# A change to a kernel

A Trainium2 kernel in raw Bass. Each change is traced through the code before it is run; then its result is given, and at the end why.

## The inputs

From the reference program:

~~~python
D_MODEL = 1024
BATCH = 1
SEQ = 1024
DEPTH = 1
GRID_W = 64
CTX_LEN = 256
EPS = 1e-6
HG_HEADS = 4
HG_DIM = 128
HG_WIDTH = HG_HEADS * HG_DIM
CHUNK = 32
ATT_HEADS = 8
ATT_KV_HEADS = 2
HEAD_DIM = 64
ATT_WIDTH = ATT_HEADS * HEAD_DIM
KV_WIDTH = ATT_KV_HEADS * HEAD_DIM
WINDOW = 128
BLOCK = 128
ROPE_THETA = 10000.0
D_FF = ((8 * D_MODEL + 3 * 256 - 1) // (3 * 256)) * 256
CTX_COLS = 3 * HG_WIDTH + 2 * KV_WIDTH
IN_COLS = CTX_COLS + 2 * HG_WIDTH + ATT_WIDTH + 2 * D_MODEL
_first_inputs = first_inputs
_narrow_inputs = first_inputs
N_GROUPS = 4
GROUP_W = D_MODEL // N_GROUPS
MIX_W = N_GROUPS * GROUP_W
SSD_HEAD_DIM = 64
SSD_HEADS = GROUP_W // SSD_HEAD_DIM
SSD_BC_GROUPS = 2
SSD_STATE = 128
SSD_CONV = 3
SSD_CHUNK = 128
SSD_XBC = GROUP_W + 2 * SSD_BC_GROUPS * SSD_STATE
SSD_IN = GROUP_W + SSD_XBC + 2 * SSD_HEADS
NA_HEAD_DIM = 64
NA_HEADS = GROUP_W // NA_HEAD_DIM
NA_KH = 8
NA_KW = 16
NA_QB = 16
NA_KSPAN = 32
NA_IN = 3 * GROUP_W
ML_HEAD_DIM = 64
def setup_inputs(seed=0):
    out = dict(first_inputs(seed))
    for name, value in second_inputs(seed + 1).items():
        if name != "x":
            out[name + "_2"] = value
    return out
def setup_inputs(seed=0):
    import zlib
    import numpy as np
    out = dict(_drawn_inputs(seed))
    spreads = {}
    factors = {'ctx': 3.575,
     'hgrn_lb_logits': 3.073,
     'q_norm_w': 8.0,
     'k_norm_w': 8.0,
     'attn_sinks': 5.25}
    for name, (base, spread) in spreads.items():
        noise = np.random.default_rng([zlib.crc32(name.encode()), seed]).standard_normal(out[name].shape)
        drawn = base * np.exp(spread * noise) if base else spread * noise
        out[name] = jnp.asarray(drawn.astype(out[name].dtype))
    for name, factor in factors.items():
        out[name] = (out[name] * factor).astype(out[name].dtype)
    return out
~~~

## The kernel

This version passes the check below. Parts that the changes do not touch are left out, as marked.

~~~python
import math
from contextlib import ExitStack
import numpy as np
import concourse.bass as bass
from concourse import mybir
F32 = mybir.dt.float32
F32R = mybir.dt.float32r
I32 = mybir.dt.int32
ALU = mybir.AluOpType
ACT = mybir.ActivationFunctionType
AX = mybir.AxisListType
P = 128
D = 1024
KT = D // P
T = 1024
TC = 256
TA = TC + T
HALF = 512
# ... lines 19 to 21 left out
BIG = 1e30
# ... lines 23 to 48 left out
M_V = 46720
M_V_END = M_V + 40 * P
# ... lines 51 to 60 left out
        self.e, self.sem, self.n = e, sem, 0
# ... lines 62 to 84 left out
        self.sem, self.base = sem, base
    def wait(self, e, n):
        e.wait_ge(self.sem, self.base + n)
# ... lines 88 to 98 left out
        self.big, self.at, self.end = big, at, end
# ... lines 100 to 123 left out
        for _ in rest:
# ... lines 125 to 128 left out
class Program:
# ... lines 130 to 144 left out
        self.ps = ctx.enter_context(nc.psum_tensor("banks", [P, 8, HALF], F32))
# ... lines 146 to 160 left out
        self.ps_full = self.sem("bank_full")
        self.ps_free = self.sem("bank_read")
# ... lines 163 to 168 left out
        self.ident = m(P)
# ... lines 170 to 177 left out
        self.eps = m(1)
# ... lines 179 to 184 left out
        self.h1 = Mem(self.big, M_H, M_END)(KT, TA)
# ... lines 186 to 192 left out
        self.gated = self.plain("quad_gated", M_H + 1024, 4 * HALF)(4, HALF)
        at = {n: M_F + 4096 + 2048 * i for i, n in enumerate((
            "b11_low", "b21_low", "b11_high", "b21_high", "b11", "b21", "b12", "t2", "b22", "t3", "b22_high", "b12_high", "b12_low", "b22_low"))}
# ... lines 196 to 222 left out
    def rounded(self, name, at, n=KT * T):
# ... lines 224 to 229 left out
    def sem(self, name):
        return self.ctx.enter_context(self.nc.semaphore(name))
    def col(self, name, i=0, n=1, parts=P):
        at = PP[name][0] + i
        return self.pp[0:parts, at:at + n]
    def param(self, name, parts=P):
        at, w = PP[name]
# ... lines 237 to 244 left out
        for engine in ("tensor", "scalar", "vector"):
# ... lines 246 to 262 left out
    def shared_sem(self, name, count):
        name = SAME_SEMAPHORE.get(name, name)
        if name not in self.shared:
            self.shared[name] = [self.sem(name), 0]
        sem, base = self.shared[name]
        self.shared[name][1] += count
        return Signal(sem, base)
    def together(self, name, n, scalar=None, scalar_after=None, **parts):
# ... lines 271 to 274 left out
        for engine in ("sync", "tensor", "gpsimd", "vector", "scalar"):
            todo = [s[engine] for s in last if engine in s]
            if engine == "scalar":
                todo = [v for v in [scalar] + todo + [scalar_after] if v]
# ... lines 279 to 292 left out
    def achain(self, e):
        if self._a is None:
            self._a = Chain(e, self.ach)
        return self._a
# ... lines 297 to 311 left out
    def bank_free(self, e, f):
        if f >= 8:
            e.wait_ge(self.ps_free, f - 7)
def linear_fm(pg, name, w, ktiles, act, n_tiles, spans, evac, engine, per_group=2, first=None):
    ng = n_tiles // per_group
    f0 = pg.fill
    fills = per_group * len(spans)
# ... lines 319 to 322 left out
    width = ktiles * per_group * P
# ... lines 324 to 339 left out
    def tensor(e):
        def body(i):
            for u in range(un):
                g = g0 + u
                e.wait_ge(pg.w_ready[g % 2], 16 * (g // 2 + 1) + i * (8 * un))
                slot = pg.slots[g % 2]
# ... lines 346 to 370 left out
    pg.stage(name=name, sync=sync, tensor=tensor, **{engine: read})
def linear_tm(pg, name, w, act, tiles, cols, evac, engine):
    ng = w.shape[0]
    f0 = pg.fill
# ... lines 375 to 379 left out
    def tensor(e):
        for g in range(ng):
            slot = pg.weights(e, g0 + g)
# ... lines 383 to 397 left out
    pg.stage(name=name, sync=sync, tensor=tensor, **{engine: read})
# ... lines 399 to 407 left out
        self.squared, self.added = pg.shared_sem("norm_squares", 2 * KT), pg.shared_sem("norm_added", 2 * KT - 2)
# ... lines 409 to 420 left out
        (_, s), a = self.order[i], self.adds_below(i)
# ... lines 422 to 430 left out
class Roots:
    def __init__(self, pg, squares, rs):
        self.pg, self.squares, self.rs = pg, squares, rs
        self.ms, self.rt = pg.shared_sem("norm_sums", 2), pg.shared_sem("norm_roots", 2)
        squares.roots = self
    def sum(self, e, s, bank):
        self.squares.summed(e, s)
        e.matmul(bank, self.pg.ones, self.squares.sums[:, s, :], start=True, stop=True).then_inc(self.ms.sem, 1)
# ... lines 439 to 441 left out
        self.pg.achain(e)(e.activation(v, bank, ACT.Ln, bias=self.pg.eps[:, 0:1], scale=1.0 / D))
        e.activation(v, v, ACT.Exp, scale=-0.5).then_inc(self.rt.sem, 1)
class SplitNorm:
    def __init__(self, pg, scale, shift, high, low, y, rs=None, kept=None):
        self.pg, self.scale, self.shift, self.high, self.low, self.y, self.kept = pg, scale, shift, high, low, y, kept
# ... lines 447 to 456 left out
    def take_high(self, e, s):
        for k in range(KT):
            self.scaled.wait(e, KT * s + k + 1)
            e.activation(self.high[:, k, self.half(s)], self.y[:, k, self.half(s)], ACT.Identity,
                         bias=self.shift(k)).then_inc(self.rounded.sem, 1)
# ... lines 462 to 475 left out
def linear_split(pg, name, w, evac, act=None, first=None):
    (HH, HL), (SH, SL) = pg.h_parts, pg.w_parts
    NG, fills = 4, 4
    f0 = pg.fill
# ... lines 480 to 487 left out
    pg.squares = squares = Squares(pg, [(2 * (i // fills) + t, s) for i, (t, s) in enumerate(place)])
# ... lines 489 to 604 left out
    pg.stage(name=name, sync=sync, tensor=tensor, scalar=scalar, vector=vector)
def filter_network(pg, xs):
    pg.rn_all = pg.perm_left(2 * 256)
    rn = pg.rn_all.rearrange("p (o x) -> p o x", o=2)
    pg.filter_sum, pg.filter_diff = (pg.scratch_dram(f"filter_{n}", P, NCH, 512) for n in ("sum", "diff"))
# ... lines 610 to 616 left out
    a_rd, r_rd, s_rd, f_rd, f_cp = (pg.sem(f"hy_{n}") for n in ("layer", "angle", "sine", "filter", "filter_windowed"))
# ... lines 618 to 676 left out
        ch = pg.vchain(e)
# ... lines 678 to 713 left out
    pg.filter_after = vector_after
# ... lines 715 to 718 left out
class InputSquares:
    def __init__(self, pg):
        self.pg = pg
# ... lines 722 to 756 left out
    def roots(self, e):
        for s in range(3):
            e.wait_ge(self.summed, s + 1)
            w = self.rs[s].shape[-1]
            e.activation(self.rs[s], self.pg.ps[:, 4 + s % 2, 0:w], ACT.Ln, bias=self.pg.eps[:, 0:1], scale=1.0 / D).then_inc(self.logs, 1)
# ... lines 762 to 764 left out
def modulation_first(pg):
    ng = MOD_FIRST // 2
    f0 = pg.fill
# ... lines 768 to 780 left out
    def tensor(e):
        e.wait_ge(pg.cond_ready, 1)
        for g in range(ng):
# ... lines 784 to 791 left out
            mm.then_inc(pg.ps_full, 1)
# ... lines 793 to 799 left out
    pg.input_squares = xs = InputSquares(pg)
    def vector(e):
        bias = pg.param("b_ada")
        e.wait_ge(cond_silu, 1)
        n = 0
        for g in range(ng):
# ... lines 806 to 814 left out
            e.wait_ge(pg.ps_full, f0 + g + 1)
            e.tensor_tensor(pg.mod1[:, 2 * g:2 * g + 2, :], pg.ps[:, f0 + g % 2, 0:4].rearrange("p (a b) -> p a b", b=2),
                            bc(bias[:, 2 * g:2 * g + 2], [P, 2, 2]), ALU.add).then_inc(pg.ps_free, 1)
# ... lines 818 to 825 left out
    pg.stage(name="modulation_1", sync=in_turn(filt["sync_load"], sync, filt["sync_store"]), tensor=weave(filt["tensor"], tensor),
             gpsimd=xs.pool, scalar=in_turn(lb_exps, weave(filt["scalar"], scalar)),
             vector=in_turn(lb_terms, weave(filt["vector"], vector), lb_bounds, filt["stored"]))
# ... lines 829 to 831 left out
    bank = pg.ps[:, 1, :]
# ... lines 833 to 838 left out
    pg.stage(name=name, sync=lambda e: sync(e, scaled), tensor=lambda e: of_half.sum(e, 1, bank),
             scalar=lambda e: of_half.root(e, 1, bank), vector=vector)
def setup(pg):
    pg.cond_ready = pg.sem("cond_ready")
    const = pg.sem("constants_set")
    pg.x_loaded = pg.sem("x_loaded")
    pg.ctx_raw = Mem(pg.big, M_W1, M_END)(KT, TC)
    def pool(e):
        e.dma_start(pg.pp, pg.d["params"]).then_inc(pg.loaded, 16)
        e.dma_start(pg.ident, pg.d["ident"]).then_inc(pg.loaded, 16)
# ... lines 849 to 851 left out
        ch = pg.vchain(e)
# ... lines 853 to 861 left out
    pg.stage(name="setup", gpsimd=pool, vector=vector, scalar=scalar, tensor=tensor)
    modulation_first(pg)
def bounds(pg):
    pg.lb = pg.perm_left(8)
    pg.one_minus_lb = pg.perm_left(8)
# ... lines 867 to 874 left out
    def differences(e):
        ch = pg.vchain(e)
        lb = pg.param("lb")
# ... lines 878 to 888 left out
        ch = pg.vchain(e)
# ... lines 890 to 897 left out
def modulation_rest(pg, part, at=None):
# ... lines 899 to 932 left out
def window_attention(pg):
# ... lines 934 to 941 left out
    S = mx_(4, 641)
# ... lines 943 to 946 left out
    V = Mem(pg.big, M_V, M_V_END)(TA // P, 4 * P)
    pg.hgrn_v = V
    yat = Mem(pg.big, M_YAT, M_YHG)(4, T)
    pg.yat = yat
    h1 = pg.h1
# ... lines 952 to 962 left out
    def q_tensor(e):
        for g in range(2):
            slot = pg.weights(e, q_group + g)
            for n, (t, s) in enumerate(order):
# ... lines 967 to 969 left out
                for k in range(KT):
                    if g == 0 and t == 0:
                        n_ready.wait(e, KT * s + k + 1)
                    mm = e.matmul(pg.ps[:, f % 8, :], slot[:, (2 * k + t) * P:(2 * k + t + 1) * P], h1[:, k, a:b],
                                  start=(k == 0), stop=(k == KT - 1))
                mm.then_inc(pg.ps_full, 1)
    def q_scalar(e):
        for s, (_, dst, j) in enumerate(spans):
            for k in range(KT):
                n_scaled.wait(e, KT * s + k + 1)
                e.activation(dst[:, k, :], dst[:, k, :], ACT.Identity, bias=pg.mod1[:, k, j:j + 1]).then_inc(n_ready.sem, 1)
        beside[1](e)
        e.wait_ge(pg.ps_free, q_fill)
        for g in range(2):
            for n, (t, s) in enumerate(order):
                f = q_fill + 4 * g + n
                e.wait_ge(pg.ps_full, f + 1)
                e.activation(q[:, 2 * g + t, s * HALF:(s + 1) * HALF], pg.ps[:, f % 8, :], ACT.Copy).then_inc(pg.ps_free, 1)
# ... lines 988 to 992 left out
    pg.stage(name="attention_q", sync=q_sync, tensor=q_tensor)
    beside = modulation_rest(pg, 0)
    pg.stages[-1].update(gpsimd=beside[0], scalar=q_scalar, vector=in_turn(q_vector, whole(beside[2]), pg.filter_after))
    def k_out(e, tile, s, bank, ab):
        return e.activation(kk[:, ab[0]:ab[1]], bank, ACT.Copy)
    linear_fm(pg, "attention_k", pg.d["w_k"], KT, lambda k, a, b: h1[:, k, a:b], 1, ALL, k_out, "scalar", per_group=1)
# ... lines 999 to 1002 left out
    NT = TA // P
    FILLS, BANKS = 3 * NT, (3, 6, 7)
    f0 = pg.fill
    g0 = pg.take_groups([f0 + NT * (g + 1) for g in range(3)])
    pg.fill += FILLS
    mod_pool, _, mod_steps = modulation_rest(pg, 1, pg.at())
# ... lines 1009 to 1023 left out
    def v_tensor(e):
        for i in range(FILLS):
            g, t = divmod(i, NT)
            slot = pg.weights(e, g0 + g)
            e.wait_ge(pg.ps_free, f0 + max(i - 2, 0))
            cols = P if g == 0 else 2 * P
            for k in range(KT):
                mm = e.matmul(pg.ps[:, BANKS[i % 3], 0:cols], h1[:, k, t * P:(t + 1) * P], slot[:, k * cols:(k + 1) * cols],
                              start=(k == 0), stop=(k == KT - 1))
            mm.then_inc(pg.ps_full, 1)
            yield
    def v_scalar(e, i):
        g, t = divmod(i, NT)
        e.wait_ge(pg.ps_full, f0 + i + 1)
        e.activation(V[:, t, 256 * (g - 1):256 * g], pg.ps[:, BANKS[i % 3], 0:256], ACT.Copy).then_inc(pg.ps_free, 1)
    def v_vector(e, i):
        e.wait_ge(pg.ps_full, f0 + i + 1)
# ... lines 1041 to 1057 left out
    def p_scalar(e):
        for t, (v, _, _) in enumerate(tiles):
            e.activation(rr[t], v, ACT.Square).then_inc(squares.sem, 1)
        for t in range(5):
            sums.wait(e, t + 1)
            for s, (a, b) in enumerate(spans_of(t)):
                ins = e.activation(rr[t][:, a:b], pg.ps[:, s, 0:b - a], ACT.Ln, bias=pg.eps[:, 0:1], scale=1.0 / 64)
# ... lines 1065 to 1067 left out
            for i in range(max(3 * t, NT), 3 * t + 3 if t < 4 else 0):
                if i == NT:
                    e.wait_ge(pg.ps_free, f0 + NT)
                v_scalar(e, i)
        logs.wait(e, 5)
        for t in range(5):
            e.activation(rr[t], rr[t], ACT.Exp, scale=-0.5).then_inc(roots.sem, 1)
        for i in range(12, FILLS):
            v_scalar(e, i)
    def p_vector(e):
        ch = pg.vchain(e)
# ... lines 1079 to 1081 left out
        for i in range(NT):
# ... lines 1083 to 1086 left out
        def scale(t):
# ... lines 1088 to 1092 left out
        scale(0)
        for t in range(5):
            if t + 1 < 5:
                scale(t + 1)
# ... lines 1097 to 1102 left out
        for _ in modulations:
            pass
    pg.stage(name="attention_rotate", sync=v_sync, gpsimd=in_turn(pool, mod_pool), scalar=p_scalar,
             tensor=weave(p_tensor, v_tensor), vector=p_vector)
# ... lines 1107 to 1114 left out
    bank_of = lambda i: turned_in[:, 896 * (i % 2):896 * (i % 2) + 640].rearrange("p (b c) -> p b c", c=P)
# ... lines 1116 to 1122 left out
    def tensor(e):
# ... lines 1124 to 1137 left out
        def turn(i):
# ... lines 1139 to 1141 left out
            for b in ((0, 1, 2, 3, 4), (1, 2, 3, 4, 0))[i % 2]:
                if i and b == 4 * (1 - i % 2):
                    e.wait_ge(pt, i)
                mm = e.transpose(bank_of(i)[:, b, :], S[:, i % 4, b * P:(b + 1) * P], pg.ident)
# ... lines 1146 to 1168 left out
    def vector(e):
        ch = pg.vchain(e)
        for p in range(N // 2):
            for i in (2 * p, 2 * p + 1):
# ... lines 1173 to 1178 left out
                ch(e.tensor_tensor_reduce(S[:, i % 4, 0:640], pg.ps[:, 2 * (i % 2):2 * (i % 2) + 2, :]
# ... lines 1180 to 1183 left out
            for i in (2 * p, 2 * p + 1):
                e.wait_ge(ex, i + 1)
                ch(e.reciprocal(ri[:, i:i + 1], rs[:, i:i + 1]))
                e.tensor_scalar(S[:, i % 4, 0:640], S[:, i % 4, 0:640], ri[:, i:i + 1], None, ALU.mult).then_inc(pr, 1)
    core_at = pg.at()
    def gpsimd(e):
        e.wait_ge(pg.stage_done, 3 * core_at)
        for i in range(N):
# ... lines 1192 to 1195 left out
            e.tensor_copy(S[:, i % 4, 640:641], pg.col("sink", h)).then_inc(sinks, 1)
    def scalar(e):
        def copy(i):
# ... lines 1199 to 1203 left out
            e.activation(PT[:, g, :, j * P:(j + 1) * P], bank_of(i), ACT.Copy).then_inc(pt, 1)
        for p in range(N // 2 + 3):
            if 1 <= p <= N // 2:
                copy(2 * p - 2)
            if p < N // 2:
                for i in (2 * p, 2 * p + 1):
                    e.wait_ge(sinks, i + 1)
                    e.wait_ge(sm, i + 1)
                    e.activation(S[:, i % 4, :], S[:, i % 4, :], ACT.Exp, bias=nm[:, i:i + 1],
                                 accum_out=rs[:, i:i + 1]).then_inc(ex, 1)
            if p >= 4 and p % 2 == 0:
# ... lines 1215 to 1217 left out
                e.activation(yat[:, 2 * half:2 * half + 2, n * P:(n + 1) * P],
                             pg.ps[:, 7, out_of(v)].rearrange("p (a b) -> p a b", b=P), ACT.Copy).then_inc(yo, 1)
            if 1 <= p <= N // 2:
                copy(2 * p - 1)
    pg.stage(name="attention", tensor=tensor, vector=vector, gpsimd=gpsimd, scalar=scalar)
def hgrn(pg):
    C = 32
    NC = TA // C
    NT = TA // P
    HEADS = 4
    m = Mem(pg.big, M_W1, M_END)
    V = pg.hgrn_v
    B, Cn = m(2, TA), m(2, TA)
    Q, G = m(2, T), m(2, T)
    tri = m(2, P).bitcast(I32)
    reset = m(TA)
    assert m.at <= M_V
    m = Mem(pg.big, M_V_END, M_END)
    YT = m(T // P, P)
    dec = m(2, NC)
    junk = m(P)
    ss = m(8)
    m = Mem(pg.big, M_X, M_H)
    A = m(4, TA)
    S = m(16, P)
    KT_ = m(4, P)
    SM = m(4, P)
    yhg = Mem(pg.big, M_YHG, M_W1)(HEADS, T)
    pg.yhg = yhg
    h1 = pg.h1
    k_at = pg.at()
    tables = pg.shared_sem("tables_loaded", 32)
    f0 = pg.fill
    spans = [[(0, a, b) for a, b in ALL] + [(1, a, b) for a, b in ALL], [(0, a, b) for a, b in LAT] + [(1, a, b) for a, b in LAT]]
    gates, others = [(0, v) for v in spans[0]], [(1, v) for v in spans[1]]
    fills = gates + others
    FH, FG = len(fills), len(gates)
    g0 = pg.take_groups([f0 + FH * h + n for h in range(HEADS) for n in (FG, FH)])
    pg.fill += FH * HEADS
    (f_rd, l_rd, c_rd, n_rd, e_rd, q_rd, t_rd, k_cp, u_rd, s_rd, sc_rd, sm_rd, o_rd, o_cp,
# ... lines 1258 to 1274 stand in the diff
        e.wait_ge(pg.stage_done, 3 * k_at)
        e.dma_start(tri, pg.d["tri_32"]).then_inc(tables.sem, 16)
        e.dma_start(reset, pg.d["reset_32"]).then_inc(tables.sem, 16)
    def sync(e):
# ... lines 1279 to 1330 stand in the diff
                    t = tile_of(k, d)
                    if k >= 2:
# ... lines 1333 to 1357 stand in the diff
        if f0:
            e.wait_ge(pg.ps_free, f0)
        def store(h, which):
            for n in which:
                part, (t, a, b) = fills[n]
# ... lines 1363 to 1369 stand in the diff
                    ins = e.activation((Q, G)[t][:, h % 2, a - TC:b - TC], bank, ACT.Silu)
                ins.then_inc(pg.ps_free, 1)
        def square(h, s):
            k, d = divmod(s, 2)
            t = tile_of(k, d) - 2
            e.wait_ge(o_cp, 16 * h + s - 3)
            n = 8 * h + s - 12
            if n:
                r_sq.wait(e, n)
# ... lines 1379 to 1416 stand in the diff
        ch(e.memset(SM, 0.0))
        def gated(h):
            y_turned.wait(e, h + 1)
            for s in range(2):
                half = slice(s * HALF, (s + 1) * HALF)
# ... lines 1422 to 1434 stand in the diff
                b = B[:, d, :] if d == 0 else B[:, d, ::-1]
                e.tensor_tensor_scan(b, reset, b, 0.0, ALU.mult, ALU.add).then_inc(c_rd, 1)
                ch(e.tensor_scalar(a[d], a[d], -1.0, 1.0, ALU.mult, ALU.add))
            for d in range(2):
                e.wait_ge(n_rd, 2 * h + d + 1)
                ch(e.tensor_tensor(Cn[:, d, :], a[d], Cn[:, d, :], ALU.mult))
                e.wait_ge(e_rd, 2 * h + d + 1)
                end = C - 1 if d == 0 else 0
# ... lines 1443 to 1455 stand in the diff
                    E = 20 * h + s
                    t = tile_of(k, d)
                    e.wait_ge(u_rd, E + 1)
                    if k >= 4:
                        e.wait_ge(o_rd, 16 * h + 2 * (k - 2) + d - 4 + 1)
                    if E:
                        e.wait_ge(s_rd, E)
                    for n in range(4):
                        c = n if d == 0 else 3 - n
# ... lines 1465 to 1471 stand in the diff
                            ins.then_inc(s_rd, 1)
                    if k >= 2:
                        L = 16 * h + s - 4
# ... lines 1475 to 1493 stand in the diff
    pg.stage(name="hgrn", gpsimd=pool, sync=sync, tensor=tensor, scalar=scalar, vector=vector)
def merge(pg):
    BR, GA, N = 4 * KT, 4 * KT, 3 * KT
    h1, x = pg.h1, pg.x
    mixed_high, mixed_low = pg.h_parts
    y = Mem(pg.big, M_YAT, M_W1)(KT, T)
    staging = Mem(pg.big, M_W1 + KT * T, M_END)(4, HALF)
    m = Mem(pg.big, M_YAT, M_W1)
    B, sg = m(2, 2, T), m(2, 4, HALF)
    dram = pg.scratch_dram("branches", KT, P, 2, T)
    again = pg.sem("x_loaded_again")
# ... lines 1505 to 1530 left out
    pg.merge_ring_0_used = lambda e: full.wait(e, sum(item(N - 3)[0:2]))
    pg.merge_full = lambda e: full.wait(e, BR + GA)
    def pool(e):
# ... lines 1534 to 1538 left out
        for slot in range(4):
            e.wait_ge(stored[slot], 16 * KT)
        for n in range(KT):
            if n >= 2:
                e.wait_ge(part_b, 2 * (n - 1))
            e.dma_start(B[:, n % 2], dram[n]).then_inc(branch[n % 2], 16)
# ... lines 1545 to 1581 left out
    def scalar(e):
        def weights(i):
            if i < N:
                loaded[i % 3].wait(e, 16 * (i // 3 + 1))
                e.activation(pg.ring_high[i % 3], pg.ring_raw[i % 3], ACT.Copy).then_inc(high.sem, 1)
        def mixed(n, s):
            e.wait_ge(summed, 2 * n + s + 1)
            e.activation(mixed_high[:, n, half(s)], sg[:, n % 2, 2 * s, :], ACT.Copy).then_inc(mix_high, 1)
        weights(0)
        for k in (4, 5, 6, 7, 0, 1, 2, 3):
            e.activation(pg.y_high[:, k, :], y[:, k, :], ACT.Copy).then_inc(y_high.sem, 1)
        weights(1)
        for i in range(N):
            first, n_pieces, n, _ = item(i)
            for q in range(n_pieces):
# ... lines 1597 to 1601 left out
                if i < KT:
                    if p >= 4:
                        e.wait_ge(stored[p % 4], 16 * (p // 4))
                    e.activation(staging[:, p % 4, :], bank, ACT.Copy).then_inc(read.sem, 1)
                else:
# ... lines 1607 to 1609 left out
                    elif n >= 2:
# ... lines 1611 to 1614 left out
            if i < KT:
                e.activation(pg.h1_high[:, i, :], h1[:, i, TC:TA], ACT.Copy).then_inc(h_high, 1)
        for s in range(2):
            mixed(KT - 1, s)
    def vector(e):
# ... lines 1620 to 1628 left out
        def mix(n, s):
# ... lines 1630 to 1634 left out
            e.tensor_tensor(b, b, B[:, n % 2, 0, half(s)], ALU.mult).then_inc(part_a, 1)
            e.tensor_tensor(a, a, B[:, n % 2, 1, half(s)], ALU.mult).then_inc(part_b, 1)
# ... lines 1637 to 1648 left out
        for i in range(N):
            weights(i + 2)
            if i < KT:
                e.wait_ge(h_high, i + 1)
                e.tensor_tensor(pg.h1_low[:, i, TC:TA], h1[:, i, TC:TA], pg.h1_high[:, i, :].bitcast(F32), ALU.subtract).then_inc(h_split, 1)
                continue
            n, g = divmod(i - KT, 2)
            for s in range(2):
                if g == 1:
                    mix(n, s)
                elif n:
# ... lines 1660 to 1662 left out
    pg.stage(name="merge", sync=sync, gpsimd=pool, tensor=tensor, scalar=scalar, vector=vector)
# ... lines 1664 to 1683 left out
class Quad:
    def __init__(self, pg, name, w_gu, scale, shift, hidden, x_kept, blocks):
        self.blocks = blocks
        self.pg, self.w, self.scale, self.shift, self.hidden, self.x_kept = pg, w_gu, scale, shift, hidden, x_kept
# ... lines 1688 to 1691 left out
        self.f0 = pg.fill
# ... lines 1693 to 1733 left out
    def round_blocks(self, e, s, a, b):
        for k in range(a, b):
            self.scaled.wait(e, KT * s + k + 1)
            e.activation(self.block_part(s, k, "high"), self.block(s, k), ACT.Identity, bias=self.shift(k)).then_inc(self.rounded.sem, 1)
    def scale_blocks(self, e, s, a, b):
        self.roots.rt.wait(e, s + 1)
        for k in range(a, b):
            e.scalar_tensor_tensor(out=self.block(s, k), in0=self.pg.x[:, k, s * HALF:(s + 1) * HALF], scalar=self.scale(k),
# ... lines 1742 to 1748 left out
    def load_x(self, e, n):
# ... lines 1750 to 1752 left out
        elif n == 1:
# ... lines 1754 to 1772 left out
    def out_tile(self, n, s):
        return self.pg.gated[:, 2 + s, :] if n % 2 or not self.blocks else self.pg.even[:, s, :]
# ... lines 1775 to 1796 left out
        at = 4 * (n - DIRECT)
# ... lines 1798 to 1805 left out
    def weights_high(self, e, n, part):
        pg = self.pg
# ... lines 1808 to 1825 left out
        e.activation(dst, src, ACT.Copy).then_inc(self.w_high.sem, 1)
    def weights_low(self, e, n, part):
        pg = self.pg
# ... lines 1829 to 1837 left out
        pg = self.pg
# ... lines 1839 to 1858 left out
        for k, up, w_hi, _ in ks:
# ... lines 1860 to 1863 left out
        for k, up, _, w_lo in ks:
# ... lines 1865 to 1872 left out
        bank = self.bank(n, i)
# ... lines 1874 to 1936 left out
        pg = self.pg
# ... lines 1938 to 1965 left out
        at = 4 * (n // 2)
# ... lines 1967 to 1976 left out
        pg = self.pg
# ... lines 1978 to 1989 left out
    def block_high(self, e, name):
        pg = self.pg
        raw, high = pg.b_raw[name], pg.b_parts[name + "_high"]
        self.turned.wait(e, int(name[1]))
        if name in ("t1", "t4"):
            self.products.wait(e, self.done(DIRECT - 1, "up_2"))
            e.activation(high, raw, ACT.Copy).then_inc(self.high.sem, 1)
            return
        for k in range(4):
            bias = self.shift(4 + k) if name == "t2" else self.shift_change[:, k:k + 1]
# ... lines 2000 to 2002 left out
        pg = self.pg
# ... lines 2004 to 2013 left out
    def scalar(self, e, down_high):
        pg = self.pg
# ... lines 2016 to 2035 left out
        def copy(n, i, product):
# ... lines 2037 to 2042 left out
            e.activation(p[:, i, :], bank, ACT.Copy).then_inc(self.copied.sem, 1)
# ... lines 2044 to 2068 left out
        pg = self.pg
# ... lines 2070 to 2134 left out
def ffn(pg, name, w_gu, w_down, gate, scale, shift, mod=None, spill=None):
# ... lines 2136 to 2139 left out
    pg.squares = squares = Squares(pg, [(i % KT, i // KT) for i in range(2 * KT)])
    NP, f0 = FT // 2, pg.fill
# ... lines 2142 to 2155 left out
    bank_of = lambda m: (m + 6) % 8
# ... lines 2157 to 2287 left out
    pg.stage(name=name, sync=sync, gpsimd=pool, tensor=tensor, scalar=scalar, vector=vector)
# ... lines 2289 to 2295 left out
    pg.squares = squares = Squares(pg, [(t, 0) for t in range(KT)] + [(t, 1) for t in (*top_tiles, *low_tiles)])
    f0 = pg.fill
# ... lines 2298 to 2307 left out
        return sum(loads(v) for v in range(n % SLOTS, n + 1, SLOTS))
# ... lines 2309 to 2552 left out
    pg.stage(name=name, sync=sync, gpsimd=pool, tensor=tensor, scalar=scalar, vector=vector)
    pg.together(name, 2)
def block_1(pg):
    pg.x_kept, pg.kept = pg.scratch_dram("x_kept", P, KT, T), [pg.sem(f"x_kept_{s}") for s in range(2)]
# ... lines 2557 to 2580 left out
        e.activation(a1, a1, ACT.Exp, scale=-1.0).then_inc(self.exps.sem, 1)
    def scalar_log(self, e):
        _, a2, a3, _ = self.t
# ... lines 2584 to 2604 left out
        ch(e.scalar_tensor_tensor(out=v, in0=v, scalar=0.0, in1=a3, op0=ALU.max, op1=ALU.add))
# ... lines 2606 to 2622 left out
    ch(e.scalar_tensor_tensor(out=out, in0=u[:, 0:T], scalar=pg.col(w, tile), in1=out, op0=ALU.mult, op1=ALU.add))
# ... lines 2624 to 2634 left out
        at = m.at
        self.XB = m(NCH, 512)
        self.U = Mem(pg.big, at, m.at)(3, T + 2)
        at = m.at
# ... lines 2639 to 2642 left out
        at = m.at
# ... lines 2644 to 2646 left out
        self.tri = m(2, P)
# ... lines 2648 to 2651 left out
        self.YT = my(2, T)
# ... lines 2653 to 2660 left out
class Projections:
    def __init__(self, pg, m, norm):
        self.pg, self.m, self.norm = pg, m, norm
# ... lines 2664 to 2687 left out
        for g in range(len(self.groups)):
            slot = g % 4 if g < hy else (g - hy) % 3
# ... lines 2690 to 2889 left out
def to_fm(pg, name, y, tile0, gain=None, times=None, small=None, tokens=lambda c: slice(c * P, (c + 1) * P),
# ... lines 2891 to 2896 left out
    if gain:
        ss, rr, scr = small[:, 0:8], small[:, 8:16], two(small[:, 16:16 + 256])
# ... lines 2899 to 2934 left out
def ssd(pg, m):
    Z, XB, XC, ST, YT, tri, decays, Mm = m.Z, m.XB, m.XC, m.ST, m.YT, m.tri, m.decays, m.Mm
# ... lines 2937 to 2990 left out
    w_rd, u_rd, s_rd = (pg.shared_sem(f"chunk_{n}", len(order)) for n in ("weighted", "updates", "states"))
# ... lines 2992 to 3111 left out
def neighbourhood(pg, proj):
# ... lines 3113 to 3120 left out
    S = m(4, HALF)
# ... lines 3122 to 3229 left out
    def scalar(e):
# ... lines 3231 to 3233 left out
        pg.achain(e)(e.activation(rr, pg.ps[:, 0:2, :].rearrange("p a b -> p (a b)"), ACT.Ln, bias=pg.eps[:, 0:1],
                                  scale=1.0 / 256))
# ... lines 3236 to 3252 left out
def mlstm(pg, proj):
# ... lines 3254 to 3261 left out
    ST = m(2, NCH, 2 * 65)
# ... lines 3263 to 3269 left out
    tri = m(2, P)
# ... lines 3271 to 3274 left out
    A = [early(T)[0:64] for _ in range(4)]
# ... lines 3276 to 3278 left out
    YT = Mem(pg.big, M_Y2 + 4 * T, M_W2)(2, T)
# ... lines 3280 to 3410 left out
    w_rd, u_rd, s_rd = (pg.shared_sem(f"chunk_{n}", len(order)) for n in ("weighted", "updates", "states"))
# ... lines 3412 to 3449 left out
    p_rd, m_rd, x2_rd, sc_rd, y_cp = (pg.shared_sem(f"chunk_{n}", NCH) for n in (
# ... lines 3451 to 3554 left out
class Hyena:
# ... lines 3556 to 3624 left out
    def dft_vector(self, e):
# ... lines 3626 to 3628 left out
        scaled = lambda out, bank: e.scalar_tensor_tensor(out=out, in0=bank, scalar=2.0 / (2 * T), in1=pg.rn_all[0:out.shape[0]],
# ... lines 3630 to 3677 left out
    def conv_scalar(self, e):
        pg = self.pg
        e.wait_ge(self.u_loaded, 16)
        for t in range(6):
            e.activation(self.XC[:, t, :], self.U[:, t, 1:T + 1], ACT.Identity, bias=pg.col("hcb", t),
                         scale=pg.col("hcw", 6 + t)).then_inc(self.middle_tap, 1)
# ... lines 3684 to 3692 left out
def hyena(pg, h):
# ... lines 3694 to 3704 left out
    def forward(e, g0, f0, width, rhs, middle):
        for n in range(4):
            slot = pg.weights(e, g0 + n)
# ... lines 3708 to 3722 left out
    PC, QS, C, S, W = (work(2, 256) for _ in range(5))
    for o in range(2):
# ... lines 3725 to 3767 left out
        def tensor(e, g2=g2, f2=f2):
            for c in range(NCH):
                slot = pg.weights(e, g2 + c // 2)
# ... lines 3771 to 3793 left out
def block_2(pg):
# ... lines 3795 to 3884 left out
    def store(e, scaled):
        for n in range(4):
            s, k = divmod(4 * n, KT)
            scaled.wait(e, 4 * (n + 1))
            at = slice(s * HALF, (s + 1) * HALF)
            e.dma_start(pg.out[:, k:k + 4, at], h[:, k:k + 4, at]).then_inc(pg.stored, 16)
    norm_last(pg, "norm_final", half(x), half(h), lambda k: pg.col("final_g", k), pg.squares, store)
def block_2_layout(l0, o, gu):
# ... lines 3893 to 3918 left out
    bias = np.where(valid[None, None], rpb[:, :, dist], f(-BIG))
    bias = bias.reshape(2, 2, 15, 64, 64).transpose(1, 0, 3, 2, 4)
# ... lines 3921 to 4100 left out
~~~

## The check

Each version is built for the chip and then run in the instruction-level simulator with its race detector on. The run must end, and the outputs must be finite and agree with the reference within bounds. A version can fail by a data race, a semaphore race, a deadlock, NaN or inf, wrong values, a read of memory that it has not written, or a refusal by the build. The simulator fills memory that was never written with NaN and refuses most reads of bytes that still belong to an earlier tile.

## Change 1, to the kernel above

~~~diff
--- before.py
+++ after.py
@@ -1258,17 +1258,30 @@
      done) = (pg.sem(f"hgrn_{n}") for n in (
          "gates", "logs", "cums", "inverse_exps", "exps", "operands", "turned", "keys", "updates", "states",
          "scores", "masked", "outputs", "summed", "head_done"))
-    r_sq = pg.shared_sem("norm_squares", HEADS * T // P)
+    r_sq, r_lg = pg.shared_sem("norm_squares", HEADS * T // P), pg.sem("hgrn_root_logs")
     r_rt, r_sc = (pg.shared_sem(f"norm_{n}", HEADS) for n in ("roots", "scaled"))
     y_turned = pg.shared_sem("qk_turned", HEADS)
-    AHEAD = FH + 4
-    def bank_of(h, n):
-        if FH * h + n < AHEAD:
-            return (f0 + FH * h + n) % 8
-        return 7 if n < FG else 2 + n - FG
-    def beside(h):
-        todo = range(AHEAD - FH if h == 0 else 0, FG)
-        return {3 * i + 2: n for i, n in enumerate(todo)}
+    BANK = (6, 7, 6, 7, 6, 7, 6, 7, 2, 5)
+    STEPS = 2 * NT + 2
+    INSIDE = FG + 1
+    def width(n):
+        _, (_, a, b) = fills[n]
+        return b - a
+    def portions():
+        todo = [(n, k) for n in range(INSIDE) for k in range(KT)]
+        gates_width = sum(width(n) for n in range(FG)) * KT
+        out, at, done_width = [], 0, 0
+        for s in range(STEPS):
+            goal = gates_width * (s + 1) // (2 * NT - 1) if s < 2 * NT - 1 else gates_width + width(FG) * KT * (s - 2 * NT + 2) // 4
+            here = []
+            while at < len(todo) and done_width < goal:
+                here.append(todo[at])
+                done_width += width(todo[at][0])
+                at += 1
+            out.append(here)
+        return out, todo[at:]
+    in_loop, after_loop = portions()
+    finished = {n: s for s, here in enumerate(in_loop) for n, k in here if k == KT - 1}
     def tile_of(k, d):
         return k if d == 0 else ([1, 0] + list(range(NT - 1, 1, -1)))[k]
     def pool(e):
@@ -1279,52 +1292,63 @@
         for g in range(2 * HEADS):
             pg.load(e, g0 + g, pg.d["w_hgrn"][g])
     def tensor(e):
-        def project(h, which):
-            for n in which:
+        def project(h, todo):
+            for n, k in todo:
                 part, (t, a, b) = fills[n]
                 f = f0 + FH * h + n
-                if f < f0 + AHEAD:
-                    pg.bank_free(e, f)
-                elif n < FG:
-                    e.wait_ge(pg.ps_free, f)
-                elif n == FG:
-                    e.wait_ge(s_rd, 20 * h)
-                    e.wait_ge(sm_rd, 16 * h)
+                if k == 0:
+                    if h and n < 2:
+                        e.wait_ge(pg.ps_free, f - 3)
+                    elif 2 <= n < 8:
+                        e.wait_ge(pg.ps_free, f - 1)
+                    elif h and n == 8:
+                        e.wait_ge(s_rd, 20 * h)
+                    elif h and n == 9:
+                        e.wait_ge(o_cp, 16 * h)
                 slot = pg.weights(e, g0 + 2 * h + part)
-                for k in range(KT):
-                    mm = e.matmul(pg.ps[:, bank_of(h, n), 0:b - a], slot[:, (2 * k + t) * P:(2 * k + t + 1) * P],
-                                  h1[:, k, a:b], start=(k == 0), stop=(k == KT - 1))
-                mm.then_inc(pg.ps_full, 1)
+                mm = e.matmul(pg.ps[:, BANK[n], 0:b - a], slot[:, (2 * k + t) * P:(2 * k + t + 1) * P],
+                              h1[:, k, a:b], start=(k == 0), stop=(k == KT - 1))
+                if k == KT - 1:
+                    mm.then_inc(pg.ps_full, 1)
+        def all_of(which):
+            return [(n, k) for n in which for k in range(KT)]
+        def turn_outputs(h):
+            r_sc.wait(e, h + 1)
+            for t in range(T // P):
+                mm = e.transpose(pg.ps[:, t // 4, (t % 4) * P:(t % 4 + 1) * P], YT[:, t, :], pg.ident)
+            mm.then_inc(y_turned.sem, 1)
         def chunks(h):
-            e.wait_ge(pg.ps_free, f0 + max(FH * (h + 1), AHEAD))
             e.wait_ge(q_rd, 2 * h + 2)
-            for s in range(2 * NT + 2):
+            for s in range(STEPS):
                 if s < 2 * NT:
                     k, d = divmod(s, 2)
                     t = tile_of(k, d)
-                    if h or s:
-                        e.wait_ge(k_cp, 20 * h + s)
-                    e.transpose(pg.ps[:, 4, 0:P], A[:, 2 * (h % 2) + d, t * P:(t + 1) * P], pg.ident).then_inc(t_rd, 1)
+                    E = 20 * h + s
+                    if E >= 2:
+                        e.wait_ge(k_cp, E - 1)
+                    e.transpose(pg.ps[:, 4, P * (s % 2):P * (s % 2 + 1)], A[:, 2 * (h % 2) + d, t * P:(t + 1) * P], pg.ident).then_inc(t_rd, 1)
                 if 1 <= s <= 2 * NT:
                     u = s - 1
                     k, d = divmod(u, 2)
                     t = tile_of(k, d)
                     E = 20 * h + u
                     e.wait_ge(k_cp, E + 1)
-                    if E:
-                        e.wait_ge(s_rd, E)
+                    if E >= 2:
+                        e.wait_ge(s_rd, E - 1)
                     if u == 0 and h:
                         e.wait_ge(done, h)
+                        e.wait_ge(pg.ps_free, f0 + FH * h + 9)
                     for c in range(4):
                         r = slice(C * c, C * c + C)
-                        mm = e.matmul(pg.ps[:, c, 0:P], KT_[r, E % 4, :], V[r, t, h * P:(h + 1) * P], start=True, stop=True)
+                        mm = e.matmul(pg.ps[:, c, P * (u % 2):P * (u % 2 + 1)], KT_[r, E % 4, :], V[r, t, h * P:(h + 1) * P],
+                                      start=True, stop=True)
                     mm.then_inc(u_rd, 1)
                     if k >= 2:
                         L = 16 * h + u - 4
-                        if L:
-                            e.wait_ge(sm_rd, L)
-                        e.matmul(pg.ps[:, 5, 0:P], Cn[:, d, t * P:(t + 1) * P], B[:, d, t * P:(t + 1) * P],
-                                 start=True, stop=True).then_inc(sc_rd, 1)
+                        if L >= 2:
+                            e.wait_ge(sm_rd, L - 1)
+                        e.matmul(pg.ps[:, 4, 2 * P + P * (L % 2):2 * P + P * (L % 2 + 1)], Cn[:, d, t * P:(t + 1) * P],
+                                 B[:, d, t * P:(t + 1) * P], start=True, stop=True).then_inc(sc_rd, 1)
                 if s >= 2:
                     u = s - 2
                     k, d = divmod(u, 2)
@@ -1333,25 +1357,25 @@
                         L = 16 * h + u - 4
                         e.wait_ge(sm_rd, L + 1)
                         e.wait_ge(s_rd, 20 * h + u + 1)
-                        if L:
-                            e.wait_ge(o_cp, L)
-                        bank = pg.ps[:, 6, 0:P]
+                        if L >= 2:
+                            e.wait_ge(o_cp, L - 1)
+                        if u == 4:
+                            e.wait_ge(pg.ps_free, f0 + FH * (h + 1))
+                        bank = pg.ps[:, 5, P * (L % 2):P * (L % 2 + 1)]
                         e.matmul(bank, SM[:, L % 4, :], V[:, t, h * P:(h + 1) * P], start=True, stop=False)
                         for n in range(4):
                             c = n if d == 0 else 3 - n
                             mm = e.matmul(bank[C * c:C * c + C, :], B[:, d, t * P + C * c:t * P + C * c + C],
                                           S[:, 8 * d + (4 * k + n) % 8, :], start=False, stop=True)
                         mm.then_inc(o_rd, 1)
-                if h + 1 < HEADS and s in beside(h):
-                    project(h + 1, [beside(h)[s]])
+                if h + 1 < HEADS:
+                    project(h + 1, in_loop[s])
             if h + 1 < HEADS:
-                project(h + 1, range(FG, FH))
-            r_sc.wait(e, h + 1)
-            for t in range(T // P):
-                mm = e.transpose(pg.ps[:, t // 4, (t % 4) * P:(t % 4 + 1) * P], YT[:, t, :], pg.ident)
-            mm.then_inc(y_turned.sem, 1)
-        project(0, range(FH))
-        project(1, range(AHEAD - FH))
+                project(h + 1, after_loop + all_of([FG + 1]))
+            turn_outputs(h)
+            if h + 1 < HEADS:
+                project(h + 1, all_of([FG + 2, FG + 3]))
+        project(0, all_of(range(FH)))
         for h in range(HEADS):
             chunks(h)
     def scalar(e):
@@ -1363,7 +1387,7 @@
                 if h >= 2 and n == 0:
                     e.wait_ge(done, h - 1)
                 e.wait_ge(pg.ps_full, f0 + FH * h + n + 1)
-                bank = pg.ps[:, bank_of(h, n), 0:b - a]
+                bank = pg.ps[:, BANK[n], 0:b - a]
                 if part == 0:
                     ins = e.activation(A[:, 2 * (h % 2) + t, a:b], bank, ACT.Sigmoid)
                 else:
@@ -1379,38 +1403,36 @@
             if s == 12 and h:
                 r_sc.wait(e, h)
             e.activation(junk, YT[:, t, :], ACT.Square, accum_out=ss[:, t:t + 1]).then_inc(r_sq.sem, 1)
-        store(0, range(FH))
-        for h in range(HEADS):
-            if h:
-                store(h, [FG + 1])
+        def gate_logs(h):
             for d in range(2):
                 e.wait_ge(f_rd, 2 * h + d + 1)
                 e.activation(B[:, d, :], A[:, 2 * (h % 2) + d, :], ACT.Ln).then_inc(l_rd, 1)
+        store(0, range(FG))
+        gate_logs(0)
+        for h in range(HEADS):
             for d in range(2):
                 e.wait_ge(c_rd, 2 * h + d + 1)
                 e.activation(Cn[:, d, :], B[:, d, :], ACT.Exp, scale=-1.0).then_inc(n_rd, 1)
                 e.activation(B[:, d, :], B[:, d, :], ACT.Exp).then_inc(e_rd, 1)
-            if h:
-                store(h, range(FG + 2, FH))
-            else:
-                store(1, range(AHEAD - FH))
+            store(h, range(FG, FH))
             for s in range(2 * NT):
                 E = 20 * h + s
                 e.wait_ge(t_rd, E + 1)
                 if E >= 4:
                     e.wait_ge(u_rd, E - 3)
-                e.activation(KT_[:, E % 4, :], pg.ps[:, 4, 0:P], ACT.Copy).then_inc(k_cp, 1)
-                if h + 1 < HEADS and s - 1 in beside(h):
-                    store(h + 1, [beside(h)[s - 1]])
+                e.activation(KT_[:, E % 4, :], pg.ps[:, 4, P * (s % 2):P * (s % 2 + 1)], ACT.Copy).then_inc(k_cp, 1)
+                if h + 1 < HEADS:
+                    store(h + 1, [n for n in range(FG) if finished[n] == s - 1])
                 if s - 4 >= 12:
                     square(h, s - 4)
             for s in range(2 * NT - 4, 2 * NT):
                 square(h, s)
             r_sq.wait(e, 8 * (h + 1))
-            pg.achain(e)(e.activation(ss, ss, ACT.Ln, bias=pg.eps[:, 0:1], scale=1.0 / P))
+            e.activation(ss, ss, ACT.Ln, bias=pg.eps[:, 0:1], scale=1.0 / P).then_inc(r_lg, 1)
+            if h + 1 < HEADS:
+                gate_logs(h + 1)
+            e.wait_ge(r_lg, h + 1)
             e.activation(ss, ss, ACT.Exp, scale=-0.5).then_inc(r_rt.sem, 1)
-            if h + 1 < HEADS:
-                store(h + 1, [FG])
     def vector(e):
         ch = pg.vchain(e)
         tables.wait(e, 32)
@@ -1422,13 +1444,17 @@
                 ins = e.scalar_tensor_tensor(out=yhg[:, h, half], in0=pg.ps[:, s, :], scalar=pg.col("hg_norm"), in1=G[:, h % 2, half],
                                              op0=ALU.mult, op1=ALU.mult)
             ins.then_inc(done, 1)
-        for h in range(HEADS):
-            a = [A[:, 2 * (h % 2) + d, :] for d in range(2)]
+        def forget_gates(h):
             e.wait_ge(pg.ps_free, f0 + FH * h + FG)
             for d in range(2):
                 i = 4 * d + h
-                e.tensor_scalar(a[d], a[d], pg.one_minus_lb[:, i:i + 1], pg.lb[:, i:i + 1], ALU.mult,
-                                ALU.add).then_inc(f_rd, 1)
+                a = A[:, 2 * (h % 2) + d, :]
+                e.tensor_scalar(a, a, pg.one_minus_lb[:, i:i + 1], pg.lb[:, i:i + 1], ALU.mult, ALU.add).then_inc(f_rd, 1)
+            for d in range(2):
+                ch(e.memset(S[:, 8 * d, :], 0.0))
+        forget_gates(0)
+        for h in range(HEADS):
+            a = [A[:, 2 * (h % 2) + d, :] for d in range(2)]
             for d in range(2):
                 e.wait_ge(l_rd, 2 * h + d + 1)
                 e.wait_ge(f_rd, 2 * h + d + 1)
@@ -1443,13 +1469,12 @@
                 ch(e.tensor_copy(dec[:, d, :], B[:, d, :].rearrange("p (n c) -> p n c", c=C)[:, :, end]))
                 e.tensor_tensor(a[d].rearrange("p (n c) -> p n c", c=C), Cn[:, d, :].rearrange("p (n c) -> p n c", c=C),
                                 bc(dec[:, d, :], [P, NC, C]), ALU.mult)
-                e.wait_ge(pg.ps_free, f0 + FH * h + FG + 2)
+            if h:
+                gated(h - 1)
+            e.wait_ge(pg.ps_free, f0 + FH * h + FG + 2)
+            for d in range(2):
                 e.scalar_tensor_tensor(out=B[:, d, TC:TA], in0=Q[:, h % 2, :], scalar=float(P) ** -0.5,
                                        in1=B[:, d, TC:TA], op0=ALU.mult, op1=ALU.mult).then_inc(q_rd, 1)
-            if h:
-                gated(h - 1)
-            for d in range(2):
-                ch(e.memset(S[:, 8 * d, :], 0.0))
             for s in range(2 * NT + 1):
                 if s < 2 * NT:
                     k, d = divmod(s, 2)
@@ -1465,7 +1490,8 @@
                         q = 4 * k + n
                         ins = e.scalar_tensor_tensor(
                             out=S[:, 8 * d + (q + 1) % 8, :], in0=S[:, 8 * d + q % 8, :],
-                            scalar=dec[:, d, 4 * t + c:4 * t + c + 1], in1=pg.ps[:, c, 0:P], op0=ALU.mult, op1=ALU.add)
+                            scalar=dec[:, d, 4 * t + c:4 * t + c + 1], in1=pg.ps[:, c, P * (s % 2):P * (s % 2 + 1)],
+                            op0=ALU.mult, op1=ALU.add)
                         if n < 3:
                             ch(ins)
                         else:
@@ -1475,19 +1501,22 @@
                         e.wait_ge(sc_rd, L + 1)
                         if L >= 4:
                             e.wait_ge(o_rd, L - 3)
-                        e.copy_predicated(SM[:, L % 4, :], tri[:, d, :], pg.ps[:, 5, 0:P]).then_inc(sm_rd, 1)
+                        e.copy_predicated(SM[:, L % 4, :], tri[:, d, :],
+                                          pg.ps[:, 4, 2 * P + P * (L % 2):2 * P + P * (L % 2 + 1)]).then_inc(sm_rd, 1)
                 if s >= 5:
                     k, d = divmod(s - 1, 2)
                     L = 16 * h + s - 5
                     t = tile_of(k, d) - 2
                     e.wait_ge(o_rd, L + 1)
                     o = YT[:, t, :]
-                    bank = pg.ps[:, 6, 0:P]
+                    bank = pg.ps[:, 5, P * (L % 2):P * (L % 2 + 1)]
                     if k < 6:
                         e.tensor_copy(o, bank).then_inc(o_cp, 1)
                     else:
                         e.wait_ge(o_cp, L)
                         e.tensor_tensor(o, o, bank, ALU.add).then_inc(o_cp, 1)
+            if h + 1 < HEADS:
+                forget_gates(h + 1)
             r_rt.wait(e, h + 1)
             e.tensor_tensor(YT, YT, bc(ss, [P, T // P, P]), ALU.mult).then_inc(r_sc.sem, 1)
         gated(HEADS - 1)
~~~

### Trace

1. The hunks, in order.
- Sems and tables: adds `r_lg`; `BANK`, `STEPS`, `portions`, `in_loop` and `finished` replace `bank_of` and `beside`.
- Tensor `project`: now split per k, on banks 6, 7, 2 and 5, with new `ps_free`, `s_rd` and `o_cp` waits.
- Tensor `chunks`: transposes move to halves of bank 4 columns 0:256, updates to halves of columns 0:256 in banks 0-3, scores to bank 4 columns 256:512, outputs to halves of columns 0:256 in bank 5. Waits loosen by one.
- Scalar: `gate_logs` is hoisted ahead of the head; gate stores are spread by `finished`; `r_lg` replaces the chain.
- Vector: `forget_gates` (with the S memsets) and `gated` move; the reads use the new halves.

2. Schedule numbers. NT = 10 and STEPS = 22. The spans give FG = 6 gate fills (256, 512, 512 twice) and FH = 10, matching the ten entries of `BANK`. `gates_width` = 2560·8 = 20480, and the goal at s = 18 is exactly 20480, so every gate finishes by step 18. Scalar stores at `finished[n] == s - 1`, at latest s = 19, its last trip. Fill 6 follows in steps 19 to 21, with the rest in `after_loop`. No store is dropped.

3. Are banks 6/7 refilled too early? Fill 0 of the next head waits `ps_free >= f - 3`, so fill 6 of the head before has been read. Fill 1 needs fill 7. For 2 <= n < 8, `f - 1` means fill n-2 has been read. All use the same bank as the fill named. Scalar frees in fill order, so the counts mean what they say.

4. Can that wait deadlock? A step advances about 1078 columns, so a whole fill (at least 2048) never starts and ends in one step; n-2 therefore finishes in a step before n begins. Scalar reaches that store after `t_rd` of a step already issued. Fills 0 and 1 depend on stores made before the chunk loop. No cycle here.

5. The head boundary. Scalar's `gate_logs(h + 1)` waits `f_rd`, which Vector gives in `forget_gates(h + 1)` before its `r_rt` wait. Scalar then makes the Exp and increments `r_rt`; Vector makes `r_sc`; Tensor turns, then issues fills 8 and 9. Vector's next `gated(h)` waits `y_turned`, then `ps_free` for fill 7, and gives `q_rd`. The chain moves forward.

6. Is B overwritten by the early Ln while matmuls of head h still read it? Scalar first passes `r_sq.wait(e, 8 * (h + 1))`; the last square needs `o_cp` 16h+16, which needs the last output matmul. Closed. The `ss` Ln-to-Exp dependency is held by `e.wait_ge(r_lg, h + 1)`.

7. S memset: it now runs after the loop of head h, whose last trip waits `o_rd` for the final L, so no matmul still reads slot 8d. The first reader next head is issued through `ch`, which follows the memset's `ch`.

8. Bank 2 between fill 8 and the updates: for h > 0, `ps_free, f0 + FH * h + 9` covers it. For h = 0 the wait is skipped, but `k_cp >= 1` comes from a Scalar copy issued after `store(0, range(FG, FH))`, and the Trainium skill calls the ScalarE queue strict FIFO. Bank 5 is guarded at `u == 4` by all ten fills.

9. Accumulation bits: in bank 5 the `start=True` matmul and its four `start=False` ones are consecutive for that bank, and the other half's group is already complete. In bank 4 nothing accumulates. Values are safe.

10. Byte reuse of the halves. Updates for E write half u%2 after `s_rd >= E - 1`, so states 0..E-2 have been read; E-2 used that half. Transposes wait `k_cp >= E - 1`, scores `sm_rd >= L - 1`, outputs `o_cp >= L - 1`. Since 20h and 16h are even, parity holds over heads. Byte by byte, nothing overlaps.

11. Bank by bank, are two engines in one bank at once? Take E = 5 in head 0. Tensor needs `k_cp >= 6` and `s_rd >= 4`, so states 0..3 are done. It writes `pg.ps[:, c, 128:256]` for c = 0..3. Vector, for E = 4, needs of Tensor only `u_rd >= 5` and is reading `in1=pg.ps[:, c, 0:128]`. Nothing orders state 4's reads against update 5's writes: both sides cover 128 partitions of the same bank. The removed line was `e.wait_ge(s_rd, E)`, which forced exactly that order.

12. The Trainium skill's PSUM page says that a TensorE write and a VectorE or ScalarE access in one bank and quadrant raise `PSUM_COLLISION` even at disjoint columns, with no arbitration. Disjoint halves therefore do not close step 11.

13. The same exposure elsewhere: in bank 4, Tensor transposes step s while Scalar's `KT_` copy reads step s-1 and Vector's `copy_predicated` reads the scores, and those two readers are unordered with each other as well. In bank 5, output L is written while Vector reads L-1, since only `o_cp >= L - 1` is required.

14. Does the passing code treat a bank as the unit? In `attention`, `bank_of(i)` spans columns 0:640 or 896:1536, disjoint in bytes but both touching columns 512:1024. The line `if i and b == 4 * (1 - i % 2): e.wait_ge(pt, i)` holds back only the block in that shared bank until the other copy has finished. No byte overlap explains that wait; bank sharing does.

15. Weighing: queue counts, buffers, accumulation and the cross-head chain appear to hold. What remains is unordered access by different engines to one bank, in banks 0-3, 4 and 5 from the first chunk steps of head 0, before any other trouble. Bank 4 most likely meets it first, when a transpose is issued beside the previous tile's copy. The forecast is a PSUM bank conflict; the doubt is whether the detector looks only at bytes, in which case the version would likely pass.

Verdict before the run: it fails with a data race (chance of passing: 30 in 100).

### Result

The version failed with a data race.

~~~text
PsumBankConflict: PSUM bank conflict (core 0): Activation READ(banks) and the earlier PE WRITE(banks) both use PSUM bank 4, partitions 0-31, and nothing orders them: the earlier instruction is PE instruction #1163 and engine Activation is only synchronized with PE instructions through #1157.
Prior Instruction I-4143 :  PE Matmult out=[dt.float32@banks_set+2176:[[4096, 128], [1, 128]]] in=[dt.float32@parameters_set+1513:[[2560, 128], [1, 128]], dt.float32@x_set+1408:[[8192, 128], [1, 128]]] start_tensor_calc=True stop_tensor_calc=True is_transpose=True tile_size=(128, 128) tile_position=(0, 0)  update:S[hgrn_turned]++1
Current Instruction I-18213 : ACT Activation wait:S[hgrn_turned]>=1 out=[dt.float32@x_set+7168:[[8192, 128], [1, 128]]] in=[dt.float32@banks_set+2048:[[4096, 128], [1, 128]], 0, 1, 0] func=ActivationFunctionType.Copy  update:S[hgrn_keys]++1
~~~

## Trying a fix

Step 13 found it: PE #1163 writes offset 2176, bank 4's second half, while I-18213, released by `hgrn_turned` >= 1, reads 2048. The repair restores strict turns in banks 0-3 (step 11), 4 and 5, and moves scores to bank 5, where Vector alone reads the chunk results.

~~~diff
--- before.py
+++ after.py
@@ -1325,6 +1325,6 @@
                     t = tile_of(k, d)
                     E = 20 * h + s
-                    if E >= 2:
-                        e.wait_ge(k_cp, E - 1)
+                    if E:
+                        e.wait_ge(k_cp, E)
                     e.transpose(pg.ps[:, 4, P * (s % 2):P * (s % 2 + 1)], A[:, 2 * (h % 2) + d, t * P:(t + 1) * P], pg.ident).then_inc(t_rd, 1)
                 if 1 <= s <= 2 * NT:
@@ -1334,6 +1334,6 @@
                     E = 20 * h + u
                     e.wait_ge(k_cp, E + 1)
-                    if E >= 2:
-                        e.wait_ge(s_rd, E - 1)
+                    if E:
+                        e.wait_ge(s_rd, E)
                     if u == 0 and h:
                         e.wait_ge(done, h)
@@ -1346,7 +1346,11 @@
                     if k >= 2:
                         L = 16 * h + u - 4
+                        if L:
+                            e.wait_ge(sm_rd, L)
                         if L >= 2:
-                            e.wait_ge(sm_rd, L - 1)
-                        e.matmul(pg.ps[:, 4, 2 * P + P * (L % 2):2 * P + P * (L % 2 + 1)], Cn[:, d, t * P:(t + 1) * P],
+                            e.wait_ge(o_cp, L - 1)
+                        if u == 4:
+                            e.wait_ge(pg.ps_free, f0 + FH * (h + 1))
+                        e.matmul(pg.ps[:, 5, 2 * P + P * (L % 2):2 * P + P * (L % 2 + 1)], Cn[:, d, t * P:(t + 1) * P],
                                  B[:, d, t * P:(t + 1) * P], start=True, stop=True).then_inc(sc_rd, 1)
                 if s >= 2:
@@ -1358,8 +1362,6 @@
                         e.wait_ge(sm_rd, L + 1)
                         e.wait_ge(s_rd, 20 * h + u + 1)
-                        if L >= 2:
-                            e.wait_ge(o_cp, L - 1)
-                        if u == 4:
-                            e.wait_ge(pg.ps_free, f0 + FH * (h + 1))
+                        if L:
+                            e.wait_ge(o_cp, L)
                         bank = pg.ps[:, 5, P * (L % 2):P * (L % 2 + 1)]
                         e.matmul(bank, SM[:, L % 4, :], V[:, t, h * P:(h + 1) * P], start=True, stop=False)
@@ -1500,8 +1502,8 @@
                         L = 16 * h + s - 4
                         e.wait_ge(sc_rd, L + 1)
-                        if L >= 4:
-                            e.wait_ge(o_rd, L - 3)
+                        if L:
+                            e.wait_ge(o_rd, L)
                         e.copy_predicated(SM[:, L % 4, :], tri[:, d, :],
-                                          pg.ps[:, 4, 2 * P + P * (L % 2):2 * P + P * (L % 2 + 1)]).then_inc(sm_rd, 1)
+                                          pg.ps[:, 5, 2 * P + P * (L % 2):2 * P + P * (L % 2 + 1)]).then_inc(sm_rd, 1)
                 if s >= 5:
                     k, d = divmod(s - 1, 2)
~~~

Bank 4 alternates between transpose and copy, and banks 0-3 between update and state. In bank 5, score L follows output copy L-2 and mask L-1, output L-1 precedes mask L, and output L follows copy L-1. Each wait names work of an earlier step or the same Tensor step, so no cycle appears. The new risk is the tighter interlock around bank 5 at a head's ends, or a fault in the left-out stage code; success is likelier. Chance of passing: 77 in 100.

The patched version passed the check.

The pass confirms that ordering each bank's accesses clears the reported pair and shows no second fault; the version was not run on a chip. It cures the fault: the waits order the engines themselves. It gives up the within-bank overlap, so the column halves in banks 0-3, 4 and 5 no longer buy concurrency; the spread projections and hoisted gates stay. No hunk was tested alone, so the waits for banks 0-3 and 5 are not separately proven. Offset 2176 is column 128 of bank 4, the second of the two transpose slots: that is the second quarter of the 512-column bank, not its second half.

## Why change 1 failed

The deciding rule, stated by the message and by the Trainium skill's PSUM page, is that accesses by different engines to one bank and quadrant must be ordered, whichever columns they touch. Before the change, `e.wait_ge(k_cp, 20 * h + s)` held each transpose until the previous copy was done.

A chip would be harmed whenever the accesses overlap: that page measures a TensorE write against a ScalarE read raising `PSUM_COLLISION` at disjoint columns, with wrong data read.

The trace in hindsight. The forecast was right. Steps 11 and 12 decided it by treating the bank as the unit, and step 13 named the reported pair. Step 15 rightly expected bank 4 to meet it first.

The result settles step 15's doubt: the detector does not look only at bytes. The further conflicts were never reported, since the check stopped at the first: among them banks 0-3 (update 5 against state 4), bank 5 (output L against the read of L-1), and the two readers of bank 4. The patched version orders them all: `s_rd` at E and `o_cp` at L are waited for again, bank 4 is left to the transposes and their ScalarE copies, and in bank 5 scores and outputs take turns with Vector's reads through `sm_rd`, `o_cp` and `o_rd`.

To carry over. When a change double-buffers PSUM by column ranges inside one bank and loosens a wait by one, check that any two accesses by different engines to that bank that share a 32-partition quadrant are still ordered, TensorE writes against ScalarE or VectorE accesses and ScalarE against VectorE alike, two reads included; disjoint columns are not enough.
